# A change to a kernel

A Trainium2 kernel in raw Bass. Each change is traced through the code before it is run; then its result is given, and at the end why.

## The inputs

From the reference program:

~~~python
D_MODEL = 1024
BATCH = 1
SEQ = 256
DEPTH = 2
GRID_W = 64
CTX_LEN = 256
EPS = 1e-6
MLA_HEADS = 8
Q_LORA = 256
KV_LORA = 128
QK_NOPE = 64
QK_ROPE = 32
V_HEAD = 64
QK_HEAD = QK_NOPE + QK_ROPE
ROPE_BASE = 10000.0
Q_BLOCK = 128
FNET_GROUPS = 4
FNET_GROUP_DIM = 64
FNET_C = FNET_GROUPS * FNET_GROUP_DIM
CONV_C = 256
CONV_W = 31
N_BRANCH = 3
PEER_HEADS = 8
N_KEYS = 128
N_EXPERTS = N_KEYS * N_KEYS
D_KEY = 128
PEER_TOPK = 16
PEER_CHUNK = 128
KV_IN = KV_LORA + QK_ROPE
REST_SPLITS = [Q_LORA, Q_LORA + FNET_C, Q_LORA + FNET_C + 2 * CONV_C]
IN_COLS = KV_IN + Q_LORA + FNET_C + 2 * CONV_C + N_BRANCH * D_MODEL
HEAD_DIM = 64
N_HEADS = D_MODEL // HEAD_DIM
SWA_Q_HEADS = N_HEADS // 2
SWA_KV_HEADS = max(1, SWA_Q_HEADS // 4)
MOBA_HEADS = N_HEADS - SWA_Q_HEADS
SWA_WIDTH = SWA_Q_HEADS * HEAD_DIM
SWA_KV_WIDTH = SWA_KV_HEADS * HEAD_DIM
MOBA_WIDTH = MOBA_HEADS * HEAD_DIM
MIX_WIDTH = SWA_WIDTH + MOBA_WIDTH
SWA_WINDOW = 128
SWA_BLOCK = 128
MOBA_BLOCK = 256
def setup_inputs(seed=0):
    out = dict(first_inputs(seed))
    for name, value in second_inputs(seed + 1).items():
        if name != "x":
            out[name + "_2"] = value
    return out
def setup_inputs(seed=0):
    import zlib
    import numpy as np
    out = dict(_drawn_inputs(seed))
    spreads = {}
    factors = {'ctx': 3.669,
     'g_norm1': 6.839,
     'g_ckv': 8.0,
     'g_cq': 8.0,
     'g_qn': 8.0,
     'g_kn': 8.0,
     'b_dw': 6.181,
     'g_cln': 8.0,
     'b_cln': 8.0,
     'g_norm2': 4.405,
     'ada_b_2': 8.919,
     'mix_b_in_2': 20.298,
     'attn_sinks_2': 18.407,
     'group_gain_2': 22.096,
     'norm_pre_2': 6.517,
     'norm_post_2': 7.055}
    for name, (base, spread) in spreads.items():
        noise = np.random.default_rng([zlib.crc32(name.encode()), seed]).standard_normal(out[name].shape)
        drawn = base * np.exp(spread * noise) if base else spread * noise
        out[name] = __import__('jax').numpy.asarray(drawn.astype(out[name].dtype))
    for name, factor in factors.items():
        out[name] = (out[name] * factor).astype(out[name].dtype)
    return out
~~~

## The kernel

This version passes the check below. Parts that the changes do not touch are left out, as marked.

~~~python
import math
from collections import deque
from contextlib import contextmanager
import concourse.bass as bass
import numpy as np
from concourse import mybir
F32 = mybir.dt.float32
U32 = mybir.dt.uint32
ALU = mybir.AluOpType
ACT = mybir.ActivationFunctionType
AX = mybir.AxisListType.X
P = 128
D = 1024
KD = D // P
S = 256
# ... lines 16 to 34 left out
DFF = 2816
FCH = 256
# ... lines 37 to 40 left out
EARLY = 24
LATE_W = 384
# ... lines 43 to 47 left out
        self.sem, self.n = sem, 0
# ... lines 49 to 64 left out
class Program:
# ... lines 66 to 110 left out
        self.psc = nc.psum_tensor("ps", [P, 8, 512], F32)
        self.ps = self.psc.__enter__()
# ... lines 113 to 121 left out
        self.both = sb("both", [P, 2])
# ... lines 123 to 130 left out
        nc, a, ps, mod, xT, ident = self.nc, self.a, self.ps, self.mod, self.xT, self.ident
        cond, raw, wide, both = self.cond, self.condraw, self.wide, self.both
# ... lines 133 to 204 left out
        nc, ps, xT, mod, mT = self.nc, self.ps, self.xT, self.mod, self.qT
# ... lines 206 to 288 left out
        nc, ps, a, xT, hT = self.nc, self.ps, self.a, self.xT, self.hT
# ... lines 290 to 857 left out
        nc, ps, hT, branch = self.nc, self.ps, self.hT, self.branch
# ... lines 859 to 953 left out
        nc, ps, hT, branch, xT, mod = self.nc, self.ps, self.hT, self.branch, self.xT, self.mod
# ... lines 955 to 1182 left out
        nc, ps, a, hT = self.nc, self.ps, self.a, self.hT
# ... lines 1184 to 1336 left out
        nc, ps, a, ident, wring = self.nc, self.ps, self.a, self.ident, self.wring
# ... lines 1338 to 1689 left out
    def experts(self, l, weights):
        tiles = 2
        nc, ps, a, ident = self.nc, self.ps, self.a, self.ident
# ... lines 1693 to 1703 left out
        PARTS = [(0, slice(0, 1)), (0, slice(1, 2)), (0, slice(2, 4)), (0, slice(4, 8)), (1, slice(0, 8))]
# ... lines 1705 to 2061 left out
    def second_block(self):
        nc, ps, a, ones, ident, cond = self.nc, self.ps, self.a, self.ones, self.ident, self.cond
# ... lines 2064 to 2067 left out
        NCH, PARTS = DFF // FCH, (72 - EARLY) * P // LATE_W
# ... lines 2069 to 2094 left out
        def nth(F, j):
            return sum(ffn_slot(f, i) == ffn_slot(F, j) for f in range(F + 1) for i in range(NCH) if f < F or i <= j)
# ... lines 2097 to 2112 left out
        def split(F, j):
            return F * (NCH - 1) + j - 1
# ... lines 2115 to 2128 left out
        names = ("colsd", "biasd", "gated", "rowsd", "wgu0", "wgu1", "wd0", "wd1", "wm0", "wm1", "wmk", "wod", "m0", "m1", "weighted",
                 "gu", "silu", "hid", "down", "yfull", "ysq", "sum1", "root1", "xd", "xsq", "sum2", "root2", "inv2", "ha", "hb", "hfull",
# ... lines 2131 to 2133 left out
        with self.phase(*names) as (
                block, colsd, biasd, gated, rowsd, wgu0, wgu1, wd0, wd1, wm0, wm1, wmk, wod, m0, m1, weighted,
                gu, silu, hid, down, yfull, ysq, sum1, root1, xd, xsq, sum2, root2, inv2, ha, hb, hfull,
# ... lines 2137 to 2141 left out
            def _(sp):
# ... lines 2143 to 2149 left out
                def load_ffn(F):
                    l, f = divmod(F, 2)
                    wg, wu, wd = (a[n][l, f] for n in ("ffn_w_gate", "ffn_w_up", "ffn_w_down"))
                    def gate_and_up(j):
                        s = ffn_slot(F, j)
                        if j >= 2:
                            sp.wait_ge(gu.sem, 2 * NCH * F + 2 * (j - 1))
                        elif F == 2:
                            sp.wait_ge(gu.sem, 2 * NCH * F - 2 * (1 - j))
# ... lines 2159 to 2164 left out
                    def down_rows(j):
                        s = ffn_slot(F, j)
                        if j >= 2:
                            sp.wait_ge(down.sem, (NCH - 1) * F + j - 1)
                        elif F == 2:
                            sp.wait_ge(*((down.sem, (NCH - 1) * F) if j == 0 else (yfull.sem, 12)))
# ... lines 2171 to 2175 left out
                        if j == 3 and F == 2:
                            load_gates(3)
                    for j in range(2):
                        gate_and_up(j)
                        down_rows(j)
                    for j in range(2, NCH):
                        gate_and_up(j)
                        if j > 2:
                            down_rows(j - 1)
                    down_rows(NCH - 1)
                def load_mixer(l):
                    w_all = a["mix_w_in"][l].rearrange("(k p) n -> p k n", p=P)
                    def load(u, sig):
                        sp.dma_start(proj_slot(l, u), w_all[:, :, at[u]:at[u] + W[u]]).then_inc(sig.sem, 16)
                    for u in range(2):
                        sp.wait_ge(gu.sem, 2 * NCH * (2 * l + 1) - 2 * (1 - u))
                        load(u, wm[mix_slot(l, u)])
                    sp.wait_ge(down.sem, (NCH - 1) * (2 * l + 1))
                    load(3, wmk)
                    sp.wait_ge(full.sem, 17 * l + last_of[0])
                    load(2, wm[mix_slot(l, 2)])
                    sp.wait_ge(full.sem, 17 * l + last_of[1])
                    sp.wait_ge(yfull.sem, 4 * (3 * l + 1))
                    load(4, wm[mix_slot(l, 4)])
                    load_gates(3 * l + 1)
                    sp.wait_ge(full.sem, 17 * (l + 1))
                    for h in range(2):
                        sp.dma_start(wo[:, 4 * h:4 * h + 4], a["mix_w_out"][l, 512 * h:512 * (h + 1), :].rearrange("(k p) n -> p k n", p=P)).then_inc(
                            wod.sem, 16)
                    load_gates(3 * l + 2)
                for l in range(2):
                    sp.dma_start(cols_of[l][:], a["cols_second"][l]).then_inc(colsd.sem, 16)
                load_gates(0)
                load_rows(0)
                for l in range(2):
                    load_ffn(2 * l)
                    load_mixer(l)
                    load_ffn(2 * l + 1)
                for i in range(4):
                    t, c = divmod(i, 2)
                    sp.wait_ge(xd.sem, 4 * 6 + i + 1)
                    sp.dma_start(out[t * P:(t + 1) * P, c * 512:(c + 1) * 512], x2[:, t, c * 512:(c + 1) * 512]).then_inc(stored.sem, 16)
                sp.wait_ge(stored.sem, 64)
            @block.gpsimd
            def _(pool):
                for l in range(2):
                    pool.wait_ge(weighted.sem, KD * PARTS * (l + 1))
                    pool.memset(kbd, 0.0).then_inc(zeroed.sem, 1)
            @block.tensor
            def _(pe):
                mm = nc.tensor.matmul
                def turn_h(E):
                    for t in range(2):
                        for g in range(2):
                            pe.wait_ge((ha, hb)[g].sem, 2 * E + t + 1)
                            for k in range(4):
                                m = nc.tensor.transpose(ps[:, 2 * g + t, k * P:(k + 1) * P],
                                                        yc[:, t, (4 * g + k) * P:(4 * g + k + 1) * P], ident[:])
                            m.then_inc(hfull.sem, 1)
                def wait_h(E, k):
                    pe.wait_ge((outa, outb)[k // 4].sem, 4 * E + k % 4 + 1)
                def gate_up(F):
                    s = ffn_slot(F, 0)
                    pe.wait_ge(wgu[s].sem, 32 * nth(F, 0))
                    for i, k in enumerate(KORDER):
                        wait_h(3 * (F // 2) + 2 * (F % 2), k)
                        for n in range(2):
                            for q in range(2):
                                m = mm(ps[:, 6 + n, q * S:(q + 1) * S], up_slot(s, q)[:, k, n * P:(n + 1) * P], hT[:, k, 0:S],
                                       start=i == 0 and q == 0, stop=i == KD - 1, skip_group_check=True)
                            if i == KD - 1:
                                m.then_inc(gu.sem, 1)
                def split_gate_up(F, j):
                    s, n = ffn_slot(F, j), split(F, j)
                    low, high = up_slot(s, 0), up_slot(s, 1)
                    def product(bank, left, right, first):
                        for k in range(4):
                            m = mm(ps[:, bank, 0:S], left(k), right(k), start=first and k == 0, stop=k == 3, skip_group_check=True)
                        return m
                    if j == 1:
                        if F % 2:
                            pe.wait_ge(coefd.sem, 3 * (F // 2) + 3)
# ... lines 2258 to 2263 stand in the diff
                        pe.wait_ge(hid.sem, 2 * NCH * F + 2)
                    product(6, lambda k: combined_k(0, k), lambda k: sums[:, 0, k, :], True).then_inc(prods.sem, 1)
                    pe.wait_ge(tsum.sem, 4 * n + 3)
                    pe.wait_ge(hid.sem, 2 * NCH * F + 2 * j)
                    product(7, lambda k: combined_k(2, k), lambda k: high[:, k, :], True).then_inc(prods.sem, 1)
                    pe.wait_ge(kept.sem, n + 1)
                    product(4, lambda k: hT[:, 4 + k, 0:P], lambda k: low[:, 4 + k, :], False).then_inc(prods.sem, 1)
                    pe.wait_ge(took.sem, 2 * n + 1)
                    product(6, lambda k: combined_k(3, k), lambda k: high[:, 4 + k, :], False).then_inc(prods.sem, 1)
                    pe.wait_ge(took.sem, 2 * n + 2)
                    pe.wait_ge(tsum.sem, 4 * n + 4)
                    product(7, lambda k: hT[:, 4 + k, P:2 * P], lambda k: sums[:, 2, k, :], False).then_inc(gu.sem, 2)
                def turn_hidden(F, j):
                    pe.wait_ge(hidtok.sem, 2 * split(F, j) + 2)
                    for t, x in enumerate((first_of, low_of)):
                        for n in range(2):
                            m = nc.tensor.transpose(ps[:, 7, n * S + t * P:n * S + (t + 1) * P], x[:, n * P:(n + 1) * P], ident[:])
                    m.then_inc(turnedh.sem, 1)
                def down_(F, j):
                    s = ffn_slot(F, j)
                    pe.wait_ge(wdn[s].sem, 16 * nth(F, j))
                    pe.wait_ge(hid.sem, 2 * NCH * F + 2 * j + 2)
                    for t in range(2):
                        for c in range(2):
                            for k in range(2):
                                m = mm(bank(t, c), hff[:, j % 2, k, t * P:(t + 1) * P], down_slot(s)[:, k, c * 512:(c + 1) * 512],
                                       start=j == 0 and k == 0, stop=j == NCH - 1 and k == 1)
                            if j == NCH - 1:
                                m.then_inc(yfull.sem, 1)
                    if j < NCH - 1:
                        m.then_inc(down.sem, 1)
                def gate_row(b, X, c):
                    n = (GATE_AT[X % 3] * P) + c * 512
                    mm(ps[:, b, :], ones[:], lsum[:, n:n + 512], start=True, stop=True).then_inc(rowfull.sem, 1)
                def columns():
                    for i, n in enumerate((*range(8, 16), *range(24, 40))):
                        m = mm(ps[:, 6, 2 * i:2 * i + 2], lsum[:, n * P:(n + 1) * P], ones[:, 0:2], start=True, stop=True)
                    m.then_inc(colfull.sem, 1)
                def feed_forward(F):
                    l, f = divmod(F, 2)
                    gate_up(F)
# ... lines 2305 to 2311 stand in the diff
                            gate_row(4 + c, 3 * l, c)
                    down_(F, NCH - 1)
                def projection(l):
                    E = 3 * l + 1
                    pe.wait_ge(wm[mix_slot(l, 0)].sem, 16 * nth_mix(l, 0))
                    for i, k in enumerate(KORDER):
                        wait_h(E, k)
                        for n in range(4):
                            m = mm(ps[:, 4 + n, 0:S], proj_slot(l, 0)[:, k, n * P:(n + 1) * P], hT[:, k, 0:S], start=i == 0, stop=i == KD - 1)
                            if i == KD - 1:
                                m.then_inc(full.sem, 1)
                    for j, (u, n) in enumerate(tiles):
                        if u == 0:
                            continue
                        if u == 3:
                            pe.wait_ge(wmk.sem, 16 * (l + 1))
                        elif n == 0:
                            pe.wait_ge(wm[mix_slot(l, u)].sem, 16 * nth_mix(l, u))
                        if j >= 8:
                            pe.wait_ge(outd.sem, 17 * l + j - 7)
                        for k in range(KD):
                            m = mm(ps[:, (j + 4) % 8, 0:S], proj_slot(l, u)[:, k, n * P:(n + 1) * P], hT[:, k, 0:S], start=k == 0, stop=k == KD - 1)
                        m.then_inc(full.sem, 1)
                def project_v(l, g):
                    t, c = divmod(g, 2)
                    if g == 0:
                        pe.wait_ge(wm[mix_slot(l, 4)].sem, 16 * nth_mix(l, 4))
                    pe.wait_ge(outd.sem, 17 * l + (7, 8, NFM + 1, NFM + 2)[g])
                    for k in range(KD):
                        m = mm(ps[:, 2 + c, 0:VW // 2], hT[:, k, t * P:(t + 1) * P],
                               proj_slot(l, 4)[:, k, c * (VW // 2):(c + 1) * (VW // 2)], start=k == 0, stop=k == KD - 1)
                    m.then_inc(full.sem, 1)
                def attention(l):
                    def scores(i):
                        t, j = divmod(i, NP)
                        nk = P * (t + 1)
                        if i >= 2:
                            pe.wait_ge(scd.sem, 16 * l + i - 1)
                        k = kbd[:, 0 if j < 4 else j - 3, :].rearrange("p (c n) -> p c n", c=2)[:, :, 0:nk]
                        mm(ps[:, 4 + i % 2, 0:2 * nk], qt[:, j, t * P:(t + 1) * P], k, start=True, stop=True).then_inc(sfull.sem, 1)
                    def turn(i):
                        blocks = 2 * (i // NP + 1)
                        pe.wait_ge(eready.sem, 32 * l + 2 * i + 2)
                        if i >= 2:
                            pe.wait_ge(tcopied.sem, 16 * l + i - 1)
                        for b in range(blocks):
                            m = nc.tensor.transpose(ps[:, 6 + i % 2, b * P:(b + 1) * P], pr[:, i % 2, b * P:(b + 1) * P], ident[:])
                        m.then_inc(tfull.sem, 1)
                    def values(i):
                        t, j = divmod(i, NP)
                        pe.wait_ge(tcopied.sem, 16 * l + i + 1)
                        for c, h in enumerate(heads_of(j)):
                            vo = (h // 4) * HD if h < HA else HKV * HD + (h - HA) * HD
                            for b in range(t + 1):
                                m = mm(ps[:, 2 * t + h // HA, (h % HA) * HD:(h % HA + 1) * HD], pt[:, i % 2, (c * (t + 1) + b) * P:(c * (t + 1) + b + 1) * P],
                                       vt[:, b, vo:vo + HD], start=b == 0, stop=b == t)
                        m.then_inc(ofull.sem, 1)
                    def turn_y(t):
                        pe.wait_ge(ynd.sem, 2 * (2 * l + t + 1))
                        for g in range(2):
                            for k in range(4):
                                m = nc.tensor.transpose(ps[:, 2 * t + g, k * P:(k + 1) * P], ytok[:, (4 * g + k) * P:(4 * g + k + 1) * P], ident[:])
                            m.then_inc(ytfull.sem, 1)
                    def project(t, first, last):
                        for i in range(first, last):
                            c, k = divmod(i, KD)
                            if i == 0:
                                pe.wait_ge(wod.sem, 32 * (l + 1))
                                pe.wait_ge(ytd.sem, 2 * (2 * l + t + 1))
                            m = mm(bank(t, c), hT[:, k, S + t * P:S + (t + 1) * P], wo[:, k, c * 512:(c + 1) * 512], start=k == 0, stop=k == KD - 1)
                            if k == KD - 1:
                                m.then_inc(yfull.sem, 1)
                    project_v(l, 0)
                    pe.wait_ge(outd.sem, 17 * l + NFM)
                    for i in range(2 * NP + 3):
                        if i < 2 * NP:
                            scores(i)
                        if 2 <= i <= 2 * NP + 1:
                            turn(i - 2)
                        if i < 3:
# ... lines 2392 to 2429 left out
            def _(act):
# ... lines 2431 to 2483 left out
                def feed_forward(F):
                    l, f = divmod(F, 2)
                    for n in range(2):
                        act.wait_ge(gu.sem, 2 * NCH * F + n + 1)
                        run(sgf[:, 0, n, :], ps[:, 6 + n, 0:S], ACT.Silu).then_inc(silu.sem, 1)
                    for j in range(1, NCH):
# ... lines 2490 to 2495 left out
                        run(sgf[:, j % 2, 0, :], ps[:, 4, 0:S], ACT.Silu).then_inc(silu.sem, 1)
                        act.wait_ge(leftd.sem, n + 1)
                        run(sgf[:, j % 2, 1, :], left_of, ACT.Silu).then_inc(silu.sem, 1)
# ... lines 2499 to 2551 left out
            def _(dve):
# ... lines 2553 to 2643 left out
                def feed_forward(F):
# ... lines 2645 to 2658 left out
                    for n in range(2):
                        dve.wait_ge(silu.sem, 2 * NCH * F + n + 1)
                        v.tensor_tensor(hff[:, 0, n, :], sgf[:, 0, n, :], ps[:, 6 + n, S:2 * S], ALU.mult).then_inc(hid.sem, 1)
                    for j in range(1, NCH):
# ... lines 2663 to 2670 left out
                        if j + 1 < NCH:
# ... lines 2672 to 2674 left out
                        dve.wait_ge(silu.sem, 2 * NCH * F + 2 * j + 1)
                        done(dve, v.tensor_tensor(first_of, sgf[:, j % 2, 0, :], first_of, ALU.mult), hidtok)
                        dve.wait_ge(gu.sem, 2 * NCH * F + 2 * j + 2)
                        done(dve, v.tensor_tensor(left_of, ps[:, 7, 0:S], base_of, ALU.add), leftd)
                        if j + 1 < NCH:
                            last_sum(F, j + 1)
                        dve.wait_ge(silu.sem, 2 * NCH * F + 2 * j + 2)
# ... lines 2682 to 2907 left out
~~~

## The check

Each version is built for the chip and then run in the instruction-level simulator with its race detector on. The run must end, and the outputs must be finite and agree with the reference within bounds. A version can fail by a data race, a semaphore race, a deadlock, NaN or inf, wrong values, a read of memory that it has not written, or a refusal by the build. The simulator fills memory that was never written with NaN and refuses most reads of bytes that still belong to an earlier tile.

## Change 1, to the kernel above

~~~diff
--- before.py
+++ after.py
@@ -2258,6 +2258,8 @@
                         pe.wait_ge(combd.sem, 4 * (F + 1))
                     pe.wait_ge(wgu[s].sem, 32 * nth(F, j))
                     product(4, lambda k: hT[:, k, 0:P], lambda k: low[:, k, :], True).then_inc(prods.sem, 1)
+                    if j > 1:
+                        turn_hidden(F, j - 1)
                     pe.wait_ge(tsum.sem, 4 * n + 2)
                     product(5, lambda k: combined_k(1, k), lambda k: sums[:, 1, k, :], True).then_inc(prods.sem, 1)
                     if j == 1:
@@ -2305,7 +2307,7 @@
                     for j in range(1, NCH):
                         split_gate_up(F, j)
                         down_(F, j - 1)
-                        turn_hidden(F, j)
+                    turn_hidden(F, NCH - 1)
                     if f == 0:
                         pe.wait_ge(weighted.sem, KD * PARTS * (l + 1))
                         for c in range(2):
~~~

### Trace

1. The hunks.
   - Hunk 1: inside `split_gate_up(F, j)`, `turn_hidden(F, j - 1)` is added for j > 1, after the first `product(4, ...)` and before the `tsum` wait for bank 5. It touches banks 4 and 7, `hidtok`, `turnedh`, `first_of` and `low_of`.
   - Hunk 2: in `feed_forward(F)`, the per-j `turn_hidden(F, j)` leaves the loop, and one `turn_hidden(F, NCH - 1)` stands after it.

2. Trip count. NCH = 2816 // 256 = 11. Turns 1 to 9 run inside `split_gate_up` for j = 2 to 10, and turn 10 runs after the loop. That gives ten `turnedh` increments per F, in the old order. `split(F, j)` = 10F + j - 1, so turn(j - 1) waits for `hidtok` at 2(10F + j - 2) + 2. For F = 0, j = 2 this is 2, both tokens of chunk 1. The counts agree.

3. Can the delayed turn deadlock? Take F = 0, j = 2. Before the turn PE needs `down_(0, 0)` and `wgu[s]`. `down_(0, 0)` needs `hid` at 2, which chunk 0 supplies. The load for j = 2 waits for `gu` at 2, also supplied by chunk 0. For j = 6, `down_(0, 4)` needs `hid` at 10, and PE already waited for that value before the first bank 7 product of chunk 5. The load waits for `gu` at 10, reached at the end of chunk 4. Neither needs turn(5). Later in chunk 6, the wait for `hid` at 12 needs turn(5), which now stands earlier in the same call. The last turn precedes `down_(F, 10)`. No cycle shows.

4. Bank 7 and `hff`. Does turn(j - 1) overwrite unread sums in bank 7? DVE adds `ps[:, 7, 0:S]` into `left_of` after `gu`, before the chunk's second token. That token needs the second silu of `left_of`, so the `hidtok` wait covers the read. The next bank 7 product waits for `hid` at 2j, the completion of chunk j - 1's hidden data. `hff[:, (j-1) % 2]` was last read by `down_(F, j-3)`, ahead of this turn on PE, whose matmuls complete in order. These places close.

5. Bank 4. Formerly turn(j - 1) preceded `product(4, ..., True)` of chunk j. Its wait `pe.wait_ge(hidtok.sem, 2 * split(F, j) + 2)` required chunk j - 1's second silu. On ACT that follows `run(sgf[:, j % 2, 0, :], ps[:, 4, 0:S], ACT.Silu)`, so bank 4 had been read. Now the product is issued before the wait. Does another wait order ACT's read of chunk j - 1 before this write?

6. Middle trip F = 0, j = 3, from the last write of chunk 2 to bank 4 (n = 1). PE issues:
   - `took` at 3, then the second bank 6 product.
   - `took` at 4 and `tsum` at 8, then the second bank 7 product, with `gu` raised by 2.
   - `down_(0, 1)`: `wdn`, and `hid` at 4.
   - chunk 3: `wgu[s]`, then `product(4, ..., True)`, writing `ps[:, 4, 0:S]`.

   `hid` at 4 was already met before chunk 2's second bank 4 product, so it cannot cover a silu of that product's result. The `wgu` load waits for `gu` at 4, reached at the end of chunk 1. `wdn` for chunk 1 follows the initial loads of its slot. Neither names chunk 2's silu. The `coefd` and `combd` waits belong to j == 1.

7. Could `took` or `tsum` carry the silu indirectly? The `took` increments are in omitted lines. They must come before DVE passes `dve.wait_ge(gu.sem, 2 * NCH * F + 2 * j + 2)`, because PE needs both before raising `gu`. The printed DVE lines between `dve.wait_ge(silu.sem, 2 * NCH * F + 2 * j + 1)` and that `gu` wait raise only `hidtok`. On ACT, the printed run after the bank 4 silu waits for `leftd`, which itself needs `gu`. So `took` is raised ahead of the silu wait on DVE or ahead of the silu on ACT. `tsum` counts the weight sums; the fourth for chunk j + 1 comes from `last_sum(F, j + 1)` one chunk ahead. Neither printed placement ties these counts to the current bank 4 silu.

8. The consequence. ACT's read of bank 4 for chunk j - 1 and PE's overwrite for chunk j have no ordering chain. About two products and one down projection lie between them, but elapsed PE work is not a wait. The Trainium skill's PSUM page says engines must be semaphore-guarded by bank and quadrant, and that a TensorE write against a ScalarE read there is a collision. If the write lands first, the gate is also wrong.

9. Remaining places. Products into banks 5, 6 and 7 come after the inserted turn, so they keep the old guard. The `gate_row(4 + c, ...)` writes follow `turn_hidden(F, NCH - 1)` and its token wait. For j = 1 the bank 4 product follows `gate_up`, with the preceding feed-forward's final turn behind it. The fault starts at j = 2.

10. Weighing. Counts and liveness hold. The fault is the lost order between ACT's silu read of bank 4 and PE's next `product(4, ..., True)`, first at F = 0, j = 2. The detector should report it whatever the actual timing. The hidden `took` lines leave a small doubt. The forecast is a data race on PSUM bank 4.

Verdict before the run: it fails with a data race (chance of passing: 10 in 100).

### Result

The version failed with a data race.

~~~text
PsumBankConflict: PSUM bank conflict (core 0): PE WRITE(ps) and the earlier Activation READ(ps) both use PSUM bank 4, partitions 0-31, and nothing orders them: the earlier instruction is Activation instruction #1301 and engine PE is only synchronized with Activation instructions through #1300.
Prior Instruction I-23257 : ACT Activation wait:S[p13_prods]>=5 out=[dt.float32@sgf_92_set+512:[[1024, 128], [1, 256]]] in=[dt.float32@ps_set+2048:[[4096, 128], [1, 256]], 0, 1, 0] func=ActivationFunctionType.Silu  update:S[p13_silu]++1
Current Instruction I-20120 :  PE Matmult wait:S[p13_wgu0]>=64 out=[dt.float32@ps_set+2048:[[4096, 128], [1, 256]]] in=[dt.float32@wring_16_set:[[12288, 128], [1, 256]], dt.float32@hT_2_set:[[4096, 128], [1, 128]]] start_tensor_calc=True stop_tensor_calc=False tile_size=(128, 128) tile_position=(0, 0) 
~~~

## Trying a fix

Steps 5 to 8 found it: the Activation Silu behind prods>=5 reads bank 4 for chunk 1, and PE's Matmult behind wgu0>=64 overwrites it for chunk 2. PE must wait for chunk j - 1's first silu before that product; the turn can stay behind it.

~~~diff
--- before.py
+++ after.py
@@ -2258,4 +2258,6 @@
                         pe.wait_ge(combd.sem, 4 * (F + 1))
                     pe.wait_ge(wgu[s].sem, 32 * nth(F, j))
+                    if j > 1:
+                        pe.wait_ge(silu.sem, 2 * NCH * F + 2 * j - 1)
                     product(4, lambda k: hT[:, k, 0:P], lambda k: low[:, k, :], True).then_inc(prods.sem, 1)
                     if j > 1:
~~~

Chunk 0 raises `silu` twice, so chunk 1's read of bank 4 is increment 3, and j = 2 waits for exactly 3. Generally it is the odd count that DVE already uses. All five products that feed this read are issued before the wait, so no cycle shows. The second silu follows on the same engine. The remaining risk is another reader of bank 4 or a buffer dependency in the left-out ACT and DVE lines. Chance of passing: 90 in 100.

The patched version passed the check.

The pass confirms that ordering the first silu before the next bank 4 product ends the reported race, and that the added wait does not deadlock; the patched version was not run on a chip. It cures the fault without excess order. The product can no longer overlap that silu, but it still stands ahead of the moved turn's `hidtok` wait, so both hunks survive. The silu's wait counts five products, but only two of them, the two products of chunk 1 into bank 4, write the bank that it reads. The printed lines show no other place to mend; for readers and buffers in the left-out ACT and DVE lines, only the pass speaks.

## Why change 1 failed

The Trainium skill's PSUM page decides the case: TensorE and ScalarE accesses to one bank × quadrant must be ordered by a semaphore. Before the change, `turn_hidden(F, j)` stood ahead of the next chunk, and its `hidtok` wait covered ACT's bank 4 read through DVE. On a chip the missing order also permits a collision or an overwritten gate; how often it would strike was not run.

The trace in hindsight. Step 1 is wrong that the added turn touches bank 4: it writes bank 7 only, and bank 4 matters because the product into it now stands ahead of the turn's wait. Step 5 decided it by naming the lost `hidtok` guard, and step 6 checked the remaining waits on a middle trip. Step 7 rested partly on left-out lines: where `took` is raised, and that the fourth `tsum` count comes from `last_sum`. The message settles that doubt for the reported pair, since it finds nothing that orders them. The first instance is F = 0, j = 2, as step 10 said. Steps 3 and 4 found no deadlock and no bank 7 conflict; the patched version keeps the moved turn, and its pass agrees with both.

To carry over. When a wait is moved past an instruction that accesses a PSUM bank, list every access by another engine to the same bank and quadrants, read or write, which the wait ordered before that instruction, directly or through a further engine. Then check that a wait still ahead of the instruction covers each one.
